# A change to a kernel

A Trainium2 kernel in Tile for eight cores. Each change is traced through the code before it is run; then its result is given, and at the end why.

## The inputs

From the reference program:

~~~python
D_MODEL = 1024
BATCH = 1
SEQ = 2048
DEPTH = 1
DEC_BATCH = 1
DEC_SEQ = 512
PAST_LEN = 128
N_MIXERS = 4
D_FF = 4 * D_MODEL
EPS = 1e-6
POOL_WINDOWS = (2, 4, 8, 16)
N_POOL_GROUPS = len(POOL_WINDOWS)
POOL_GROUP = D_MODEL // N_POOL_GROUPS
CONV_WIDTH = 31
SGU_WIDTH = D_MODEL
SGU_HEADS = 4
SGU_HEAD_DIM = SGU_WIDTH // SGU_HEADS
SGU_CHUNK = 128
FNET_GROUPS = 4
FNET_GROUP = D_MODEL // FNET_GROUPS
N_POOL_LAYERS = (DEPTH - 0 + N_MIXERS - 1) // N_MIXERS
N_CONV_LAYERS = (DEPTH - 1 + N_MIXERS - 1) // N_MIXERS
N_SGU_LAYERS = (DEPTH - 2 + N_MIXERS - 1) // N_MIXERS
N_FNET_LAYERS = (DEPTH - 3 + N_MIXERS - 1) // N_MIXERS
kernel_name = "interleaved_pool_conv_sgu_fourier_encoder"
_drawn_inputs = setup_float32
def setup_float32(seed: int = 0) -> dict:
    key = jax.random.key(0)
    ks = jax.random.split(key, 32)
    D = D_MODEL
    def nrm(k, shape, scale):
        return jax.random.normal(k, shape, jnp.float32) * scale
    def gain(k, shape):
        return 1.0 + 0.05 * jax.random.normal(k, shape, jnp.float32)
    return {
        "x_prompt": nrm(ks[0], (BATCH, SEQ, D), 1.0),
        "x_sample": nrm(ks[1], (DEC_BATCH, DEC_SEQ, D), 1.0),
        "norm_mix_g": gain(ks[2], (DEPTH, D)),
        "norm_mlp_g": gain(ks[3], (DEPTH, D)),
        "w_up": nrm(ks[4], (DEPTH, D, D_FF), D ** -0.5),
        "w_down": nrm(ks[5], (DEPTH, D_FF, D), D_FF ** -0.5),
        "final_norm_g": gain(ks[6], (D,)),
        "pool_w": nrm(ks[7], (N_POOL_LAYERS, N_POOL_GROUPS, POOL_GROUP, POOL_GROUP), POOL_GROUP ** -0.5),
        "pool_scale": gain(ks[8], (N_POOL_LAYERS, D)),
        "conv_w_in": nrm(ks[9], (N_CONV_LAYERS, D, 2 * D), D ** -0.5),
        "conv_b_in": nrm(ks[10], (N_CONV_LAYERS, 2 * D), 0.02),
        "conv_dw": nrm(ks[11], (N_CONV_LAYERS, CONV_WIDTH, D), CONV_WIDTH ** -0.5),
        "conv_dw_b": nrm(ks[12], (N_CONV_LAYERS, D), 0.02),
        "conv_ln_g": gain(ks[13], (N_CONV_LAYERS, D)),
        "conv_ln_b": nrm(ks[14], (N_CONV_LAYERS, D), 0.02),
        "conv_w_out": nrm(ks[15], (N_CONV_LAYERS, D, D), D ** -0.5),
        "conv_b_out": nrm(ks[16], (N_CONV_LAYERS, D), 0.02),
        "sgu_w_in": nrm(ks[17], (N_SGU_LAYERS, D, 2 * SGU_WIDTH), D ** -0.5),
        "sgu_b_in": nrm(ks[18], (N_SGU_LAYERS, 2 * SGU_WIDTH), 0.02),
        "sgu_ln_g": gain(ks[19], (N_SGU_LAYERS, SGU_WIDTH)),
        "sgu_ln_b": nrm(ks[20], (N_SGU_LAYERS, SGU_WIDTH), 0.02),
        "sgu_ws": nrm(ks[21], (N_SGU_LAYERS, SGU_HEADS, SGU_CHUNK, SGU_CHUNK), SGU_CHUNK ** -0.5),
        "sgu_bs": gain(ks[22], (N_SGU_LAYERS, SGU_HEADS, SGU_CHUNK)),
        "sgu_w_out": nrm(ks[23], (N_SGU_LAYERS, SGU_WIDTH, D), SGU_WIDTH ** -0.5),
        "sgu_b_out": nrm(ks[24], (N_SGU_LAYERS, D), 0.02),
        "fnet_w_out": nrm(ks[25], (N_FNET_LAYERS, D, D), D ** -0.5),
        "fnet_b_out": nrm(ks[26], (N_FNET_LAYERS, D), 0.02),
    }
def setup_float32(seed=0):
    import zlib
    import numpy as np
    out = dict(_drawn_inputs(seed))
    spreads = {}
    factors = {}
    for name, (base, spread) in spreads.items():
        noise = np.random.default_rng([zlib.crc32(name.encode()), seed]).standard_normal(out[name].shape)
        drawn = base * np.exp(spread * noise) if base else spread * noise
        out[name] = __import__('jax').numpy.asarray(drawn.astype(out[name].dtype))
    for name, factor in factors.items():
        out[name] = (out[name] * factor).astype(out[name].dtype)
    return out
def setup_inputs():
    return {k: jnp.asarray(v).astype(jnp.bfloat16) for k, v in setup_float32(0).items()}
~~~

## The kernel

This version passes the check below.

~~~python
from contextlib import ExitStack
import ml_dtypes
import numpy as np
import concourse.bass as bass
from concourse import mybir
from concourse.libnrt import PhysicalAddress, get_dma_mask_from_physical, physical_to_logical_core_id
D = 1024
F = 4096
S_P = 2048
S_S = 512
NP_ = 256
NS_ = 64
NT = NP_ + NS_
WINS = (2, 4, 8, 16)
EPS = 1e-6
KT = D // 128
FT = F // 128
ROWS = (128, 128, 112)
REACH = (((0, 136, 0),), ((120, 256, 0),), ((0, 8, 0), (248, 320, 8)))
WID = (136, 136, 80)
BOFF = (0, 4 * WID[0], 4 * (WID[0] + WID[1]))
NBAND = 4 * sum(WID)
TOEP = 144
NSTAT = 4 * TOEP + 128
NEND = 4 * WID[2] + NS_
def input_shard_spec():
    return {}
def _rank0_of(arm):
    first = arm.logical - arm.logical % 8
    for k in range(128):
        if physical_to_logical_core_id(k, arm.node_id_4) == first:
            return PhysicalAddress.from_phys(k, node_id=arm.node_id_4)
    raise AssertionError(first)
def _inside(g, t, lo, hi, win):
    a, b = np.maximum(t - win // 2, lo), np.minimum(t + win // 2, hi)
    return (g >= a) & (g < b), b - a
def _table():
    r, t = np.arange(128)[:, None], np.arange(TOEP)[None] - 8
    stat = [_inside(r, t, -999, 999, win)[0] / win - (r == t) for win in WINS] + [np.eye(128)]
    ends = np.zeros((8, ROWS[2], NEND), np.float32)
    for pid in range(8):
        own = 256 * pid
        rows_s = min(max(64 * pid - 8, 0), S_S - 80) + np.arange(80)[:, None]
        rows_p = np.concatenate([max(own - 8, 0) + np.arange(16), min(own + 248, S_P - 16) + np.arange(16)])[:, None]
        cols_s = 64 * pid + np.arange(64)[None]
        cols_p = own + np.concatenate([np.arange(8), 248 + np.arange(8)])[None]
        mine = (rows_p >= own) & (rows_p < own + 256)
        for w, win in enumerate(WINS):
            o = w * WID[2]
            full, cnt = _inside(rows_s, cols_s, 0, S_S, win)
            ends[pid, :80, o + 16:o + 80] = full / cnt - (rows_s == cols_s)
            full, cnt = _inside(rows_p, cols_p, 0, S_P, win)
            ends[pid, 80:, o:o + 16] = full / cnt - mine * _inside(rows_p, cols_p, -9999, 9999, win)[0] / win
        ends[pid, :80, 4 * WID[2]:] = rows_s == cols_s
    return np.concatenate(stat, 1).astype(ml_dtypes.bfloat16), ends.astype(ml_dtypes.bfloat16)
def kernel(tc, ins, outs):
    nc = tc.nc
    bf, f32 = mybir.dt.bfloat16, mybir.dt.float32
    AF, OP = mybir.ActivationFunctionType, mybir.AluOpType
    ENG = mybir.EngineType
    ts = bass.ts
    stat_np, ends_np = _table()
    stat_t = nc.inline_tensor(stat_np, name="band_table")
    ends_t = nc.inline_tensor(ends_np, name="ends_table")
    x_p, x_s = ins["x_prompt"][0], ins["x_sample"][0]
    w_up = ins["w_up"][0].rearrange("(k p) f -> p k f", p=128)
    w_dn = ins["w_down"][0].rearrange("(k p) d -> p k d", p=128)
    pool_w = ins["pool_w"][0].rearrange("g (c p) e -> p (g c) e", p=128)
    out_p, out_s = outs[0][0], outs[1][0]
    pid = nc.sync.partition_id()
    before = ((pid * 255) // 8) * 8
    after = ((pid * 4077 + 4095) // 128) * 8
    s0 = ((pid * 1004) // 128) * 8
    with ExitStack() as st:
        E = st.enter_context
        c = E(tc.sbuf_pool(name="c", bufs=1))
        wup_pool = E(tc.sbuf_pool(name="wup", bufs=5))
        wk = E(tc.sbuf_pool(name="wk", bufs=3))
        ps = E(tc.psum_pool(name="ps", bufs=8))
        pro = tc.sbuf_pool(name="pro", bufs=1)
        pr = pro.__enter__()
        def bank():
            return ps.tile([128, 512], f32, name="mm")
        pw = pr.tile([128, 8, 256], bf, name="pw")
        gv = pr.tile([24, 128], bf, name="gv")
        scb = pr.tile([128, D], bf, name="scb")
        xt = [pr.tile([128, D], bf, name=f"xt{r}") for r in range(3)]
        stat = pr.tile([128, NSTAT], bf, name="stat")
        ends = pr.tile([ROWS[2], NEND], bf, name="ends")
        nc.scalar.dma_start(out=stat[:], in_=stat_t[:, :])
        for i, n in enumerate(("norm_mix_g", "norm_mlp_g")):
            nc.gpsimd.dma_start(out=gv[8 * i:8 * i + 8], in_=ins[n][0].rearrange("(k p) -> k p", p=128))
        nc.gpsimd.dma_start(out=gv[16:24], in_=ins["final_norm_g"].rearrange("(k p) -> k p", p=128))
        nc.sync.dma_start(out=xt[0][:], in_=x_p[bass.ds(pid * 256, 128), :])
        nc.sync.dma_start(out=xt[1][:], in_=x_p[bass.ds(pid * 256 + 128, 128), :])
        nc.sync.dma_start(out=xt[2][0:80], in_=x_s[bass.ds(s0, 80), :])
        nc.sync.dma_start(out=xt[2][80:96], in_=x_p[bass.ds(before, 16), :])
        nc.sync.dma_start(out=xt[2][96:112], in_=x_p[bass.ds(after, 16), :])
        nc.sync.dma_start(out=ends[:], in_=ends_t[bass.ds(pid, 1)].rearrange("o p n -> (o p) n"))
        nc.sync.dma_start(out=scb[:], in_=ins["pool_scale"][0:1, :].to_broadcast([128, D]))
        for h in range(2):
            nc.sync.dma_start(out=pw[:, ts(h, 4)], in_=pool_w[:, ts(h, 4)])
        wub = []
        wdn = c.tile([128, FT, D], bf, name="wdn")
        def load_up(b):
            t = wup_pool.tile([128, KT, 512], bf, name="wub")
            for h in range(2 if b == 0 else 1):
                ks = slice(4 * h, 4 * h + 4) if b == 0 else slice(0, KT)
                nc.sync.dma_start(out=t[:, ks], in_=w_up[:, ks, ts(b, 512)])
            wub.append(t)
        for b in range(FT // 4):
            load_up(b)
        for h in range(2):
            for b in range(4):
                nc.sync.dma_start(out=wdn[:, ts(b, 8), ts(h, 512)], in_=w_dn[:, ts(b, 8), ts(h, 512)])
        ident = stat[:, 4 * TOEP:4 * TOEP + 128]
        warm = c.tile([128, 512], bf, name="warm")
        nc.vector.memset(warm[:], 1.0)
        ones = warm[:, 0:128]
        epst = c.tile([128, 1], f32, name="epst")
        nc.vector.memset(epst[:], EPS)
        ssq = pr.tile([128, 6], f32, name="ssq")
        nc.vector.memset(ssq[:], 1.0)
        rms = pr.tile([128, 4], f32, name="rms")
        nc.scalar.activation(out=rms[:, 3:4], in_=epst[:], func=AF.Sqrt)
        gcol = c.tile([128, 24], f32, name="gcol")
        pws = pr.tile([128, 8, 256], bf, name="pws")
        diag = c.tile([128, KT, 128], bf, name="diag")
        junk = pr.tile([128, D], bf, name="junk")
        junk2 = pr.tile([128, D], bf, name="junk2")
        s1 = pr.tile([128, 3], f32, name="s1")
        band = pr.tile([128, NBAND], bf, name="band")
        dT = pr.tile([128, KT, NT], bf, name="dT")
        sq2 = pr.tile([128, KT, NT], bf, name="sq2")
        x2g = c.tile([128, KT, NT], bf, name="x2g")
        x2r = c.tile([128, KT, NT], bf, name="x2r")
        a2T = c.tile([128, FT, NT], bf, name="a2T")
        s2b = c.tile([128, NT], f32, name="s2b")
        rms2 = c.tile([128, NT], f32, name="rms2")
        def dve_square(r, part, a, b):
            nc.vector.scalar_tensor_tensor(out=junk2[0:ROWS[r], a:b], in0=xt[r][0:ROWS[r], a:b], scalar=1.0,
                                           in1=xt[r][0:ROWS[r], a:b], op0=OP.mult, op1=OP.mult,
                                           accum_out=ssq[0:ROWS[r], part:part + 1])
        def act_square(r, part, a, b):
            nc.scalar.activation(out=junk[0:ROWS[r], a:b], in_=xt[r][0:ROWS[r], a:b], func=AF.Square,
                                 accum_out=ssq[0:ROWS[r], part:part + 1])
        def scale_band(r):
            n = ROWS[r]
            nc.vector.reciprocal(s1[0:n, r:r + 1], rms[0:n, r:r + 1])
            to = band[0:n, BOFF[r]:BOFF[r] + 4 * WID[r]]
            fr = ends[:, 0:4 * WID[2]]
            if r < 2:
                to = to.rearrange("p (w c) -> p w c", w=4)
                fr = stat[:, 0:4 * TOEP].rearrange("p (w c) -> p w c", w=4)[:, :, 8 - 8 * r:8 - 8 * r + WID[r]]
            nc.vector.tensor_scalar(out=to, in0=fr, scalar1=s1[0:n, r:r + 1], scalar2=None, op0=OP.mult)
        with tc.manual_schedule(engines={ENG.PE, ENG.DVE, ENG.Activation, ENG.Pool}):
            wp = bank()
            def spin(n):
                for i in range(n):
                    nc.tensor.matmul(wp[:], lhsT=ones, rhs=warm[:], start=True, stop=True)
            spin(14)
            def scale_pool(eng, a, n):
                eng.tensor_tensor(
                    out=pws[:, a:a + n].rearrange("p (g c) e -> p g c e", c=2),
                    in0=pw[:, a:a + n].rearrange("p (g c) e -> p g c e", c=2),
                    in1=scb[:, 128 * a:128 * (a + n)].rearrange("p (g c e) -> p g c e", g=n // 2, c=1).to_broadcast([128, n // 2, 2, 256]),
                    op=OP.mult)
            scale_pool(nc.gpsimd, 0, 2)
            px, pd = {}, {}
            def place(e):
                px[e] = bank()
                for r, (a, b) in enumerate(((0, 128), (128, 256), (256, 320))):
                    rhs = ident if r < 2 else ends[0:80, 4 * WID[2]:]
                    n = ROWS[r] if r < 2 else 80
                    nc.tensor.matmul(px[e][:, a:b], lhsT=xt[r][0:n, ts(e, 128)], rhs=rhs,
                                     start=(r == 0), stop=False, skip_group_check=True)
            def root(r):
                n = ROWS[r]
                nc.scalar.activation(out=rms[0:n, r:r + 1], in_=ssq[0:n, r:r + 1], func=AF.Sqrt, scale=1.0 / D, bias=epst[0:n])
            act_square(0, 0, 0, D)
            root(0)
            dve_square(1, 1, 0, D)
            act_square(2, 2, 0, D)
            root(1)
            root(2)
            gps = bank()
            nc.tensor.matmul(gps[:, 0:24], lhsT=gv[:], rhs=ident[0:24, 0:24], start=True, stop=True)
            scale_band(0)
            nc.vector.tensor_copy(gcol[:], gps[:, 0:24])
            scale_band(1)
            scale_band(2)
            scale_pool(nc.vector, 2, 2)
            for g in range(2, 4):
                scale_pool(nc.gpsimd, 2 * g, 2)
            def pooled(k, r):
                for i, (a, b, o) in enumerate(REACH[r]):
                    o += BOFF[r] + (k // 2) * WID[r]
                    nc.tensor.matmul(pd[k][:, a:b], lhsT=xt[r][0:ROWS[r], ts(k, 128)], rhs=band[0:ROWS[r], o:o + b - a],
                                     start=(r == 0), stop=(r == 2 and i == 1), skip_group_check=True)
            def drain_pooled(k):
                if k % 2:
                    nc.scalar.activation(out=dT[:, k], in_=pd[k][:, 0:NT], func=AF.Copy, scale=gcol[:, k:k + 1])
                else:
                    nc.vector.tensor_scalar(out=dT[:, k], in0=pd[k][:, 0:NT], scalar1=gcol[:, k:k + 1], scalar2=None, op0=OP.mult)
            def mix(e):
                g = e // 2
                for cc in range(2):
                    nc.tensor.matmul(px[e][:, 0:NT], lhsT=pws[:, 2 * g + cc, ts(e % 2, 128)], rhs=dT[:, 2 * g + cc],
                                     start=False, stop=(cc == 1), skip_group_check=True)
                nc.scalar.activation(out=x2r[:, e], in_=px[e][:, 0:NT], func=AF.Copy)
                nc.vector.tensor_scalar(out=x2g[:, e], in0=x2r[:, e], scalar1=gcol[:, 8 + e:9 + e], scalar2=None, op0=OP.mult)
                if e % 2:
                    nc.vector.tensor_tensor(out=sq2[:, e], in0=x2r[:, e], in1=x2r[:, e], op=OP.mult)
                else:
                    nc.gpsimd.tensor_tensor(out=sq2[:, e], in0=x2r[:, e], in1=x2r[:, e], op=OP.mult)
            place(0)
            place(1)
            for k in range(6):
                pd[k] = bank()
            for r in range(3):
                for k in range(6):
                    pooled(k, r)
                    if r == 2:
                        drain_pooled(k)
            zz = []
            def up_k(ft, k):
                b = wub[ft // 4]
                nc.tensor.matmul(zz[ft][:, 0:NT], lhsT=b[:, k, ts(ft % 4, 128)], rhs=x2g[:, k], start=(k == 0), stop=(k == KT - 1))
            def more_pooled(k):
                pd[k] = bank()
                for r in range(3):
                    pooled(k, r)
                drain_pooled(k)
            mix(0)
            mix(1)
            more_pooled(6)
            place(2)
            mix(2)
            more_pooled(7)
            place(3)
            mix(3)
            zz.append(bank())
            zz.append(bank())
            for e in range(4, KT):
                place(e)
                for ft in range(2):
                    up_k(ft, e - 4)
                mix(e)
            for k in range(4, KT):
                for ft in range(2):
                    up_k(ft, k)
            for j in range(KT):
                nc.gpsimd.tensor_scalar(out=diag[:, j], in0=ident, scalar1=gcol[:, 16 + j:17 + j], scalar2=None, op0=OP.mult)
            def up_evac(ft):
                t = wk.tile([128, NT], bf, name="relu")
                nc.vector.scalar_tensor_tensor(out=t[:], in0=zz[ft][:, 0:NT], scalar=0.0, in1=s2b[:], op0=OP.max, op1=OP.mult)
                nc.scalar.activation(out=a2T[:, ft], in_=t[:], func=AF.Square)
            def up(ft):
                zz.append(bank())
                for k in range(KT):
                    up_k(ft, k)
            q = bank()
            for e in range(KT):
                nc.tensor.matmul(q[:, 0:NT], lhsT=ones, rhs=sq2[:, e], start=(e == 0), stop=(e == KT - 1))
            nc.scalar.activation(out=rms2[:], in_=q[:, 0:NT], func=AF.Sqrt, scale=1.0 / D, bias=epst[:])
            nc.vector.reciprocal(s2b[:], rms2[:])
            up_evac(0)
            up_evac(1)
            for ft in range(2, FT):
                up(ft)
                up_evac(ft)
            pro.__exit__(None, None, None)
            rvp = E(tc.sbuf_pool(name="rvp", bufs=1, reuse_waits="tile"))
            rv = [rvp.tile([128, 8, D], bf, name="rv0"), rvp.tile([128, 8, D], bf, name="rv1"),
                  rvp.tile([128, 4, D], bf, name="rv2")]
            cc = E(tc.collective(replica_groups=[list(range(8))], shared_outs=[r[:] for r in rv], sems=3))
            def gather(ci, yo):
                for arm in tc.SwitchCoreId([ENG.Pool]):
                    rank = arm.logical % 8
                    if rank == 0:
                        if ci == 0:
                            cc.wait_entry_barrier(synchronizes=[r[:] for r in rv])
                        cc.wait_inc(cc.sems[ci], 3 * 16 + 4 * 8, acquire=[rv[ci][:]])
                        continue
                    to = _rank0_of(arm)
                    dst = rv[ci][:, rank] if ci < 2 else rv[2][64 * (rank % 2):64 * (rank % 2) + 64, rank // 2]
                    cc.remote_dma(dst, yo[:], remote_sem=cc.sems[ci], pid=to.pnc, routing_id=to.rid,
                                  dma_engine_mask=get_dma_mask_from_physical(arm.pa.phys, to.phys))
                first = pid == 0
                if ci < 2:
                    dst = out_p.rearrange("(r c p) d -> c p r d", c=2, p=128)[ci]
                    nc.sync.dma_start(out=dst[:, 0], in_=yo[:], cond=first)
                    nc.sync.dma_start(out=dst[:, 1:8], in_=rv[ci][:, 1:8], cond=first)
                else:
                    dst = out_s.rearrange("(s q) d -> q s d", q=128)
                    nc.sync.dma_start(out=out_s[0:64], in_=yo[:], cond=first)
                    nc.sync.dma_start(out=dst[64:128, 0], in_=rv[2][64:128, 0], cond=first)
                    nc.sync.dma_start(out=dst[:, 1:4], in_=rv[2][:, 1:4], cond=first)
            def down(j, c0, n):
                m = bank()
                for f in range(FT):
                    nc.tensor.matmul(m[:, 0:n], lhsT=wdn[:, f, ts(j, 128)], rhs=a2T[:, f, c0:c0 + n], start=(f == 0), stop=(f == FT - 1))
                u = wk.tile([128, 128], bf, name="u")
                nc.vector.tensor_tensor(out=u[:, 0:n], in0=m[:, 0:n], in1=x2r[:, j, c0:c0 + n], op=OP.add)
                sq = wk.tile([128, 128], bf, name="sq")
                nc.scalar.activation(out=sq[:, 0:n], in_=u[:, 0:n], func=AF.Square)
                return u, sq
            def post(j, n, u, sq, y, ss):
                nc.tensor.matmul(ss[0:n, 0:1], lhsT=sq[:, 0:n], rhs=ones[:, 0:1], start=(j == 0), stop=(j == KT - 1))
                nc.tensor.matmul(y[j // 4][0:n, ts(j % 4, 128)], lhsT=u[:, 0:n], rhs=diag[:, j], start=True, stop=True)
            def finish(ci, n, y, ss, yo):
                r3 = wk.tile([128, 1], f32, name="r3")
                s3 = wk.tile([128, 1], f32, name="s3")
                nc.scalar.activation(out=r3[0:n], in_=ss[0:n, 0:1], func=AF.Sqrt, scale=1.0 / D, bias=epst[0:n])
                nc.vector.reciprocal(s3[0:n], r3[0:n])
                nc.scalar.activation(out=yo[:, 0:512], in_=y[0][0:n], func=AF.Copy, scale=s3[0:n])
                nc.vector.tensor_scalar(out=yo[:, 512:1024], in0=y[1][0:n], scalar1=s3[0:n], scalar2=None, op0=OP.mult)
                gather(ci, yo)
            pend = None
            for ci, (c0, n) in enumerate(((0, 128), (128, 128), (256, 64))):
                y = (bank(), bank())
                ss = bank()
                yo = c.tile([n, D], bf, name=f"yo{ci}")
                for j in range(KT):
                    u, sq = down(j, c0, n)
                    if pend:
                        pend()
                    def pend(a=(j, n, u, sq, y, ss), b=(ci, n, y, ss, yo), last=(j == KT - 1)):
                        post(*a)
                        if last:
                            finish(*b)
            pend()
~~~

## The check

Each version is built for the chip and then run in the instruction-level simulator with its race detector on. The run must end, and the outputs must be finite and agree with the reference within bounds. A version can fail by a data race, a semaphore race, a deadlock, NaN or inf, wrong values, a read of memory that it has not written, or a refusal by the build. The simulator fills memory that was never written with NaN and refuses most reads of bytes that still belong to an earlier tile. Tile gives a tile its slot at its first write; tiles of one tag take their slots in the order in which the code first writes them, while other ready work may be reordered; a deadlock over slots is found when the kernel is built.

## Change 1, to the kernel above

~~~diff
--- before.py
+++ after.py
@@ -15,6 +15,7 @@
 EPS = 1e-6
 KT = D // 128
 FT = F // 128
+DS = D // 2 + 1
 ROWS = (128, 128, 112)
 REACH = (((0, 136, 0),), ((120, 256, 0),), ((0, 8, 0), (248, 320, 8)))
 WID = (136, 136, 80)
@@ -271,31 +272,44 @@
                 up_evac(ft)
             pro.__exit__(None, None, None)
             rvp = E(tc.sbuf_pool(name="rvp", bufs=1, reuse_waits="tile"))
-            rv = [rvp.tile([128, 8, D], bf, name="rv0"), rvp.tile([128, 8, D], bf, name="rv1"),
-                  rvp.tile([128, 4, D], bf, name="rv2")]
-            cc = E(tc.collective(replica_groups=[list(range(8))], shared_outs=[r[:] for r in rv], sems=3))
-            def gather(ci, yo):
+            near = [rvp.tile([128, 3, D], bf, name=f"near{i}") for i in range(2)]
+            far = [rvp.tile([128, 4, D], bf, name=f"far{i}") for i in range(2)]
+            near.append(rvp.tile([128, 2, DS], f32, name="near2"))
+            far.append(rvp.tile([128, 2, DS], f32, name="far2"))
+            os_near = rvp.tile([128, 2, D], bf, name="os_near")
+            os_far = rvp.tile([128, 2, D], bf, name="os_far")
+            ysend = rvp.tile([64, DS], f32, name="ysend")
+            ysend_y = ysend[:].bitcast(bf)
+            nc.gpsimd.memset(near[2][:], 0.0)
+            nc.gpsimd.memset(far[2][:], 0.0)
+            shared = [t[:] for t in near + far]
+            cc = E(tc.collective(replica_groups=[list(range(8))], shared_outs=shared, sems=6))
+            def send(ci, src, a, b, first=False, last=False):
                 for arm in tc.SwitchCoreId([ENG.Pool]):
                     rank = arm.logical % 8
                     if rank == 0:
-                        if ci == 0:
-                            cc.wait_entry_barrier(synchronizes=[r[:] for r in rv])
-                        cc.wait_inc(cc.sems[ci], 3 * 16 + 4 * 8, acquire=[rv[ci][:]])
+                        if first:
+                            cc.wait_entry_barrier(synchronizes=shared)
+                        if last:
+                            times = 3 if ci == 2 else 1
+                            cc.wait_inc(cc.sems[2 * ci], 3 * 16 * times, acquire=[near[ci][:]])
+                            cc.wait_inc(cc.sems[2 * ci + 1], 4 * 8 * times, acquire=[far[ci][:]])
                         continue
                     to = _rank0_of(arm)
-                    dst = rv[ci][:, rank] if ci < 2 else rv[2][64 * (rank % 2):64 * (rank % 2) + 64, rank // 2]
-                    cc.remote_dma(dst, yo[:], remote_sem=cc.sems[ci], pid=to.pnc, routing_id=to.rid,
+                    if ci < 2:
+                        dst = near[ci][:, rank - 1] if rank < 4 else far[ci][:, rank - 4]
+                    else:
+                        half = slice(64 * (rank % 2), 64 * (rank % 2) + 64)
+                        dst = (near if rank < 4 else far)[2][half, rank // 2 % 2, a:b]
+                    cc.remote_dma(dst, src[:, a:b], remote_sem=cc.sems[2 * ci + rank // 4], pid=to.pnc, routing_id=to.rid,
                                   dma_engine_mask=get_dma_mask_from_physical(arm.pa.phys, to.phys))
+            def gather(ci, yo):
+                send(ci, yo, 0, D, first=(ci == 0), last=True)
                 first = pid == 0
-                if ci < 2:
-                    dst = out_p.rearrange("(r c p) d -> c p r d", c=2, p=128)[ci]
-                    nc.sync.dma_start(out=dst[:, 0], in_=yo[:], cond=first)
-                    nc.sync.dma_start(out=dst[:, 1:8], in_=rv[ci][:, 1:8], cond=first)
-                else:
-                    dst = out_s.rearrange("(s q) d -> q s d", q=128)
-                    nc.sync.dma_start(out=out_s[0:64], in_=yo[:], cond=first)
-                    nc.sync.dma_start(out=dst[64:128, 0], in_=rv[2][64:128, 0], cond=first)
-                    nc.sync.dma_start(out=dst[:, 1:4], in_=rv[2][:, 1:4], cond=first)
+                dst = out_p.rearrange("(r c p) d -> c p r d", c=2, p=128)[ci]
+                nc.sync.dma_start(out=dst[:, 0], in_=yo[:], cond=first)
+                nc.sync.dma_start(out=dst[:, 1:4], in_=near[ci][:], cond=first)
+                nc.sync.dma_start(out=dst[:, 4:8], in_=far[ci][:], cond=first)
             def down(j, c0, n):
                 m = bank()
                 for f in range(FT):
@@ -308,25 +322,60 @@
             def post(j, n, u, sq, y, ss):
                 nc.tensor.matmul(ss[0:n, 0:1], lhsT=sq[:, 0:n], rhs=ones[:, 0:1], start=(j == 0), stop=(j == KT - 1))
                 nc.tensor.matmul(y[j // 4][0:n, ts(j % 4, 128)], lhsT=u[:, 0:n], rhs=diag[:, j], start=True, stop=True)
+            def root3(n, ss):
+                r3 = wk.tile([128, 1], f32, name="r3")
+                nc.scalar.activation(out=r3[0:n], in_=ss[0:n, 0:1], func=AF.Sqrt, scale=1.0 / D, bias=epst[0:n])
+                return r3
             def finish(ci, n, y, ss, yo):
-                r3 = wk.tile([128, 1], f32, name="r3")
+                r3 = root3(n, ss)
                 s3 = wk.tile([128, 1], f32, name="s3")
-                nc.scalar.activation(out=r3[0:n], in_=ss[0:n, 0:1], func=AF.Sqrt, scale=1.0 / D, bias=epst[0:n])
                 nc.vector.reciprocal(s3[0:n], r3[0:n])
                 nc.scalar.activation(out=yo[:, 0:512], in_=y[0][0:n], func=AF.Copy, scale=s3[0:n])
                 nc.vector.tensor_scalar(out=yo[:, 512:1024], in0=y[1][0:n], scalar1=s3[0:n], scalar2=None, op0=OP.mult)
                 gather(ci, yo)
+            def scale_rows(eng, to, fr):
+                s3 = fr[:, D // 2:DS]
+                fr = fr.bitcast(bf)
+                if eng is nc.scalar:
+                    eng.activation(out=to, in_=fr[:, 0:D], func=AF.Copy, scale=s3)
+                else:
+                    eng.tensor_scalar(out=to, in0=fr[:, 0:D], scalar1=s3, scalar2=None, op0=OP.mult)
+            def sample_post(j, y, ss):
+                if j == 3:
+                    nc.scalar.activation(out=ysend_y[:, 0:512], in_=y[0][0:64], func=AF.Copy)
+                    send(2, ysend, 0, 256)
+                elif j == 6:
+                    nc.scalar.activation(out=ysend_y[:, 512:896], in_=y[1][0:64, 0:384], func=AF.Copy)
+                    send(2, ysend, 256, 448)
+                elif j == 7:
+                    r3 = root3(64, ss)
+                    nc.vector.tensor_copy(ysend_y[:, 896:D], y[1][0:64, 384:512])
+                    nc.vector.reciprocal(ysend[:, D // 2:DS], r3[0:64])
+                    send(2, ysend, 448, DS, last=True)
+                    first = pid == 0
+                    dst = out_s.rearrange("(s q) d -> q s d", q=128)
+                    scale_rows(nc.vector, os_near[0:64, 0], ysend[:])
+                    nc.sync.dma_start(out=dst[0:64, 0], in_=os_near[0:64, 0], cond=first)
+                    scale_rows(nc.vector, os_near[64:128, 0], near[2][64:128, 0])
+                    scale_rows(nc.scalar, os_near[:, 1], near[2][:, 1])
+                    nc.sync.dma_start(out=dst[64:128, 0], in_=os_near[64:128, 0], cond=first)
+                    nc.sync.dma_start(out=dst[:, 1], in_=os_near[:, 1], cond=first)
+                    for i in range(2):
+                        scale_rows(nc.vector, os_far[:, i], far[2][:, i])
+                        nc.sync.dma_start(out=dst[:, 2 + i], in_=os_far[:, i], cond=first)
             pend = None
             for ci, (c0, n) in enumerate(((0, 128), (128, 128), (256, 64))):
                 y = (bank(), bank())
                 ss = bank()
-                yo = c.tile([n, D], bf, name=f"yo{ci}")
+                yo = c.tile([n, D], bf, name=f"yo{ci}") if ci < 2 else None
                 for j in range(KT):
                     u, sq = down(j, c0, n)
                     if pend:
                         pend()
                     def pend(a=(j, n, u, sq, y, ss), b=(ci, n, y, ss, yo), last=(j == KT - 1)):
                         post(*a)
-                        if last:
+                        if b[0] == 2:
+                            sample_post(a[0], a[4], a[5])
+                        elif last:
                             finish(*b)
             pend()
~~~

### Trace

**Step 1. Inventory.**
- Constants: `DS = 513`.
- Receive buffers: `rv` becomes `near[0..1]` [128,3,D] bf16, `far[0..1]` [128,4,D] bf16, and `near[2]`, `far[2]` [128,2,DS] f32. New tiles are `os_near`, `os_far`, `ysend` and its view `ysend_y`. Two Pool memsets are added, and `sems` goes from 3 to 6.
- `send` replaces the switch in `gather`; it slices `a:b`, chooses semaphore `2*ci + rank//4`, and splits the wait in two.
- `gather` keeps only the prompt stores, now three per chunk.
- `root3` is taken out of `finish`.
- `scale_rows` and `sample_post` are new; the sample tile travels unscaled, in three pieces.
- The chunk loop sets `yo` to None for ci 2 and calls `sample_post` after each `post`.

**Step 2. Space.** `rvp` was 40960 bytes per partition. It is now 2·6144 + 2·8192 + 2·4104 + 2·4096 + 2052 = 47124 bytes, and `c` loses `yo2`, 2048 bytes. With `c` near 106 KB, `wup` at 40960 and `wk` under 4 KB, the sum is near 198000 bytes against about 212992 usable. About 15 KB remain, so the pool fits.

**Step 3. Prompt indices.** Rank 1 writes `near[ci][:, 0]`, rank 3 slot 2, rank 4 `far[ci][:, 0]`, rank 7 slot 3. The stores are `dst[:, 1:4]` from `near[ci][:]` and `dst[:, 4:8]` from `far[ci][:]`, so rank r lands at r. `send(ci, yo, 0, D, ...)` slices the whole row. Shapes [128,3,D] and [128,4,D] match.

**Step 4. Sample indices.** `out_s` row = 128·s + q, and rank r owns rows 64r to 64r+63, so s = r//2 and the half is r%2. In `(near if rank < 4 else far)[2][half, rank // 2 % 2, a:b]`, rank 1 gives near, rows 64:128, slot 0; rank 2 gives rows 0:64, slot 1; rank 4 gives far slot 0; rank 7 gives far rows 64:128, slot 1. The stores send near slot 1 to s=1 and far slots 0 and 1 to `2 + i`. Every row is covered once; rank 0's rows come from `ysend`.

**Step 5. Pieces in bytes.** Words 0:256 are bf16 columns 0:512, written at j=3. Words 256:448 are columns 512:896, written at j=6 from `y[1][0:64, 0:384]`. Words 448:513 are columns 896:1024 plus word 512, the reciprocal. The three cover the row with no gap. Each later write touches bytes that no earlier send reads, so a send still in flight is not overwritten. `scale_rows` reads `fr[:, D // 2:DS]`, word 512, and bf16 0:1024, all written. The last piece is 260 bytes per row; the Trainium skill's DMA page says that under 512 bytes the engine does a read-modify-write, which it lists as a condition for line rate. Each byte here belongs to one piece only.

**Step 6. Is each count reachable?** The passing code waits for `3 * 16 + 4 * 8` from seven senders, so three of them give 16 and four give 8. The new code assumes that ranks 1 to 3 are the three. Three cores besides rank 0 on a four-core die fit that, but the mapping from logical rank to mask lies in helper functions not printed. The group sizes do match: ranks 1, 2, 3 use `sems[2*ci]` and ranks 4 to 7 use `sems[2*ci + 1]`. For ci 2, three sends each give 144 and 96, and `times = 3` waits for exactly these. Nothing printed contradicts the assignment; it remains a risk of a hang.

**Step 7. Could a partial set of increments meet a wait?** The DMA page warns that DMAs in flight on one semaphore can meet a partial threshold. Here `sems[4]` and `sems[5]` are waited on only when `last` is set, at the whole total, with no further increments. The total needs every engine of every send, so early completions cannot replace missing ones. Chunks 0, 1 and 2 have separate semaphores.

**Step 8. Who writes what is read on ranks 1 to 7?** The `scale_rows` calls have no condition, so every core reads `near[2]` and `far[2]`. Only rank 0 receives data there. The lines `nc.gpsimd.memset(near[2][:], 0.0)` and its twin fill them elsewhere with zeros, so no NaN arises; the stores carry `cond=first`. `near[0]`, `far[0]` and their like are read only by conditional stores.

**Step 9. Can the memset on rank 0 land after a remote write?** The memsets are issued on Pool before `tc.collective(... shared_outs=shared ...)`, which names both tiles, and rank 0 later calls `wait_entry_barrier(synchronizes=shared)`. Senders must know that rank 0's buffers are free, since these bytes belonged to `pro` in any case, so the readiness signal depends on the earlier accesses to `shared_outs`. The signal's internals are not printed. The memset is a tracked write to a listed tile and precedes it in the code. On rank 0, `acquire=[near[ci][:]]` and the `far` counterpart order the later DVE and ACT reads.

**Step 10. PSUM.** `post` for j=0..3 fills `y[0]` with closed groups; a later `start=True` clears bits, not data. At j=6 ACT reads `y[1]` columns 0:384, while `post` j=7 writes columns 384:512 in the same bank. Is that a collision? Same-bank pairs from two engines within one tile are serialized by the dependency tracker, so the matmul waits for ACT. The DVE copy then waits for that matmul. `root3` reads `ss`, another bank, after its stop at j=7. Bank allocation order is the same as before: two `y`, one `ss`, one `m` per trip.

**Step 11. Operand legality.** `tensor_scalar` and `activation` take [P,1] f32 scalars at word 512 or 1025 of the row, 4-byte aligned. Inputs, scalar and output share start partition 0 or 64. `reciprocal` writes f32 in SBUF from SBUF. Pool touches only SBUF. Remote source and destination are both f32 with equal shapes, [64, 256], [64, 192], [64, 65].

**Step 12. Cycles and rounding.** Rank 0's first two ci 2 arms are empty, so Pool blocks only in the last one. Senders need rank 0's readiness, which precedes every `wait_inc`. DVE and ACT wait for Pool after producing all their earlier outputs, and nothing that feeds Pool follows. `r3` is written three times and `s3` twice, with three slots each. Rounding `y` to bf16 before scaling adds one bf16 rounding, small against bf16 output.

**Step 13. Weighing.** No fault was established. The riskiest new access is the remote write into `near[2]` and `far[2]` after a local memset; the readiness signal, which depends on the earlier accesses to `shared_outs=shared`, closes it. The second risk is the 16-versus-8 split by rank, which agrees with the old total. The forecast is a pass, with a hang or a race at entry as the remaining chances.

Verdict before the run: it passes the check (chance of passing: 77 in 100).

### Result

The version passed the check.

## Why change 1 passed

A near version produced NaN or inf:

~~~text
concourse.bass_interp.WorkerFailure: Worker process crashed during simulation: 8 (exit code 1)
Worker 8 raised bass_rust.NonfiniteError: ysend_751 has 1 nan elements, 0.01201923076923077%
~~~

From that version to this one:

~~~diff
--- before.py
+++ after.py
@@ -16,5 +16,5 @@
 KT = D // 128
 FT = F // 128
-DS = D + 2
+DS = D // 2 + 1
 ROWS = (128, 128, 112)
 REACH = (((0, 136, 0),), ((120, 256, 0),), ((0, 8, 0), (248, 320, 8)))
@@ -275,9 +275,10 @@
             near = [rvp.tile([128, 3, D], bf, name=f"near{i}") for i in range(2)]
             far = [rvp.tile([128, 4, D], bf, name=f"far{i}") for i in range(2)]
-            near.append(rvp.tile([128, 2, DS], bf, name="near2"))
-            far.append(rvp.tile([128, 2, DS], bf, name="far2"))
+            near.append(rvp.tile([128, 2, DS], f32, name="near2"))
+            far.append(rvp.tile([128, 2, DS], f32, name="far2"))
             os_near = rvp.tile([128, 2, D], bf, name="os_near")
             os_far = rvp.tile([128, 2, D], bf, name="os_far")
-            ysend = rvp.tile([64, DS], bf, name="ysend")
+            ysend = rvp.tile([64, DS], f32, name="ysend")
+            ysend_y = ysend[:].bitcast(bf)
             nc.gpsimd.memset(near[2][:], 0.0)
             nc.gpsimd.memset(far[2][:], 0.0)
@@ -334,5 +335,6 @@
                 gather(ci, yo)
             def scale_rows(eng, to, fr):
-                s3 = fr[:, D:DS].bitcast(f32)
+                s3 = fr[:, D // 2:DS]
+                fr = fr.bitcast(bf)
                 if eng is nc.scalar:
                     eng.activation(out=to, in_=fr[:, 0:D], func=AF.Copy, scale=s3)
@@ -341,14 +343,14 @@
             def sample_post(j, y, ss):
                 if j == 3:
-                    nc.scalar.activation(out=ysend[:, 0:512], in_=y[0][0:64], func=AF.Copy)
-                    send(2, ysend, 0, 512)
+                    nc.scalar.activation(out=ysend_y[:, 0:512], in_=y[0][0:64], func=AF.Copy)
+                    send(2, ysend, 0, 256)
                 elif j == 6:
-                    nc.scalar.activation(out=ysend[:, 512:896], in_=y[1][0:64, 0:384], func=AF.Copy)
-                    send(2, ysend, 512, 896)
+                    nc.scalar.activation(out=ysend_y[:, 512:896], in_=y[1][0:64, 0:384], func=AF.Copy)
+                    send(2, ysend, 256, 448)
                 elif j == 7:
                     r3 = root3(64, ss)
-                    nc.vector.tensor_copy(ysend[:, 896:D], y[1][0:64, 384:512])
-                    nc.vector.reciprocal(ysend[:, D:DS].bitcast(f32), r3[0:64])
-                    send(2, ysend, 896, DS, last=True)
+                    nc.vector.tensor_copy(ysend_y[:, 896:D], y[1][0:64, 384:512])
+                    nc.vector.reciprocal(ysend[:, D // 2:DS], r3[0:64])
+                    send(2, ysend, 448, DS, last=True)
                     first = pid == 0
                     dst = out_s.rearrange("(s q) d -> q s d", q=128)
~~~

The place most easily broken is the packed row: bf16 values of `y` and one f32 reciprocal share `ysend`, and the remote send reads both under a single dtype.

In the near version the tile was bf16 with `DS = D + 2`. `nc.vector.reciprocal(ysend[:, D:DS].bitcast(f32), r3[0:64])` put an f32 into two bf16 elements, and `send(2, ysend, 896, DS, last=True)` read them as bf16. The message gives 1 NaN at 0.01201923076923077 %, so 8320 elements: 64 rows × (1026 − 896) = 64 × 130, the third piece exactly. The low 16 bits of an f32 are arbitrary. The version that passed computes the same `y` and the same reciprocal, so both were finite, and the upper half of a finite f32 has no all-ones exponent. The NaN was therefore the low half of one row's reciprocal, with an all-ones bf16 exponent and a nonzero fraction.

`ysend = rvp.tile([64, DS], f32, name="ysend")` prevents this. Word 512 is read as the f32 it is. Every other word holds two bf16 values and takes its sign and exponent from the upper one, so finite `y` gives finite words. The finiteness check is shown by the message. The send has the same dtype at both ends, so a chip would likely copy the bytes unharmed (not run).

The trace in hindsight. The forecast was right, but no step asked whether the packed words are finite under the dtype of the send. Step 11 came nearest ("Remote source and destination are both f32"), and step 8 ruled out NaN only for the memset buffers.

Step 12 is false twice. "Pool blocks only in the last one": `cc.wait_inc` by default executes nothing and holds no engine. "DVE and ACT wait for Pool": the reads of `near[2]` and `far[2]` wait for the counts through `acquire=`.

The space total recounts to 197648 bytes, and 144 and 96 are right. Step 6 rested on helpers not printed, step 9 on an unprinted entry signal; the pass settles both for the simulator only.

To carry over. When a change packs bf16 data and an f32 scalar into one tile for a send, check that every element is finite under the dtype in which the send reads it: an f32 split into bf16 halves can show a NaN, while finite bf16 pairs read as f32 stay finite.
